# A change to a kernel

A Trainium2 kernel in raw Bass. Each change is traced through the code before it is run; then its result is given, and at the end why.

## The inputs

From the reference program:

~~~python
D_MODEL = 2048
BATCH = 1
SEQ = 256
DEPTH = 2
CHUNK = 64
N_A = DEPTH // 2
N_B = DEPTH - N_A
CONV_WIDTH = 31
SB_HEADS = 16
SB_HEAD_DIM = D_MODEL // SB_HEADS
Q_BLOCK = 128
PEER_HEADS = 8
N_KEYS = 128
N_EXPERTS = N_KEYS * N_KEYS
PEER_TOPK = 16
D_QUERY = 256
D_QHALF = D_QUERY // 2
TOKEN_BLOCK = 128
ALPHA = (2.0 * DEPTH) ** 0.25
DEEPNORM_BETA = (8.0 * DEPTH) ** -0.25
LN_EPS = 1e-5
kernel_name = "yoco_conformer_stickbreaking_peer"
_drawn_inputs = setup_inputs
def setup_inputs(seed: int = 0) -> dict:
    key = jax.random.key(seed)
    ks = jax.random.split(key, 20)
    D = D_MODEL
    f32 = jnp.float32
    nrm = lambda k, shape, scale: jax.random.normal(k, shape, f32) * scale
    return {
        "x": jax.random.normal(ks[0], (BATCH, SEQ, D), f32),
        "conv_w_in": nrm(ks[1], (N_A, D, 2 * D), D ** -0.5),
        "conv_b_in": nrm(ks[2], (N_A, 2 * D), 0.02),
        "conv_w_dw": nrm(ks[3], (N_A, CONV_WIDTH, 1, D), CONV_WIDTH ** -0.5),
        "conv_b_dw": nrm(ks[4], (N_A, D), 0.02),
        "conv_ln_g": 1.0 + nrm(ks[5], (N_A, D), 0.02),
        "conv_ln_b": nrm(ks[6], (N_A, D), 0.02),
        "conv_w_out": nrm(ks[7], (N_A, D, D), D ** -0.5 * DEEPNORM_BETA),
        "conv_b_out": nrm(ks[8], (N_A, D), 0.02),
        "attn_w_kv": jnp.concatenate([
            nrm(ks[9], (D, D), D ** -0.5),
            nrm(ks[10], (D, D), D ** -0.5 * DEEPNORM_BETA)], axis=1),
        "attn_w_q": nrm(ks[11], (N_B, D, D), D ** -0.5),
        "attn_w_o": nrm(ks[12], (N_B, D, D), D ** -0.5 * DEEPNORM_BETA),
        "peer_w_q": nrm(ks[13], (DEPTH, D, PEER_HEADS * D_QUERY), D ** -0.5),
        "peer_sub_keys": nrm(ks[14], (DEPTH, PEER_HEADS, 2, N_KEYS, D_QHALF), D_QHALF ** -0.5),
        "peer_u": nrm(ks[15], (DEPTH, N_EXPERTS, D), D ** -0.5),
        "peer_v": nrm(ks[16], (DEPTH, N_EXPERTS, D), DEEPNORM_BETA),
        "ln_g": 1.0 + nrm(ks[17], (DEPTH, 2, D), 0.02),
        "ln_b": nrm(ks[18], (DEPTH, 2, D), 0.02),
    }
def setup_inputs(seed=0):
    import zlib
    import numpy as np
    out = dict(_drawn_inputs(seed))
    spreads = {}
    factors = {}
    for name, (base, spread) in spreads.items():
        noise = np.random.default_rng([zlib.crc32(name.encode()), seed]).standard_normal(out[name].shape)
        drawn = base * np.exp(spread * noise) if base else spread * noise
        out[name] = __import__('jax').numpy.asarray(drawn.astype(out[name].dtype))
    for name, factor in factors.items():
        out[name] = (out[name] * factor).astype(out[name].dtype)
    return out
~~~

## The kernel

This version passes the check below. Parts that the changes do not touch are left out, as marked.

~~~python
from contextlib import ExitStack
import concourse.bass as bass
from concourse import mybir
F32 = mybir.dt.float32
F32R = mybir.dt.float32r
U32 = mybir.dt.uint32
F8 = mybir.dt.float8e4
ALU = mybir.AluOpType
ACT = mybir.ActivationFunctionType
AX_X = mybir.AxisListType.X
P = 128
LN_EPS = 1e-5
TOPK = 16
RING = 4
# ... lines 15 to 18 left out
BATCH = 4
# ... lines 20 to 30 left out
ROUTING = (("keys", 0, 0, 1), ("pairs", 0, 0, 1), ("keys", 0, 1, 2), ("pairs", 0, 1, 2), ("part", 0, 0, 2),
           ("keys", 1, 0, 2), ("keys", 0, 2, 4), ("pairs", 0, 2, 4), ("keys", 0, 4, 6), ("pairs", 0, 4, 6), ("part", 0, 2, 4),
           ("keys", 0, 6, 8), ("pairs", 0, 6, 8), ("logits", 0, 0, 8), ("part", 0, 4, 8), ("gate", 0, 0, 8),
           ("pairs", 1, 0, 2), ("keys", 1, 2, 4), ("pairs", 1, 2, 4),
           ("keys", 1, 4, 6), ("pairs", 1, 4, 6), ("keys", 1, 6, 8), ("pairs", 1, 6, 8),
           ("part", 1, 0, 4), ("logits", 1, 0, 8), ("part", 1, 4, 8), ("gate", 1, 0, 8))
PART_STEPS = 16
PAIR_ROWS = 4
# ... lines 39 to 44 stand in the diff
    _, S, D = x.shape
    KC = D // P
    TB = S // P
    W = conv_w_dw.shape[1]
    PAD = W - 1
    HEADS = D // P
    LAYERS, PH, _, NKEY, DQ = peer_sub_keys.shape
# ... lines 52 to 64 left out
    HALF = D // 2
# ... lines 66 to 75 left out
    def route_at(kind, tb, first):
        n = ROUTING.index(next(r for r in ROUTING if r[:3] == (kind, tb, first)))
        return sum(route_steps(r[0], r[3] - r[2]) for r in ROUTING[:n])
    def part_done(tb, first):
        return route_at("part", tb, first) + PART_STEPS
    ROUTE_STEPS = sum(route_steps(r[0], r[3] - r[2]) for r in ROUTING)
    Q = D // 512
    PANELS = 8
    assert TB == 2 and KC == 16 and Q == 4 and NKEY == P and DQ == P and HC == KC and EARLY == U_RING
# ... lines 85 to 91 stand in the diff
    U_OUT, U_WQ = first_half(P_OUT), [first_half(n) for n in P_WQ]
    U_K, U_V, U_Q, U_O = first_half(P_K), first_half(P_V), first_half(P_Q), first_half(P_O)
    TOKEN_MAJOR = (range(U_OUT, U_OUT + HALVES), range(U_V, U_V + HALVES), range(U_O, U_O + HALVES))
    with ExitStack() as ctx:
        def sb(name, shape, dt=F32):
            return ctx.enter_context(nc.sbuf_tensor(name, shape, dt))
        def sem(name):
            return ctx.enter_context(nc.semaphore(name))
        ps = ctx.enter_context(nc.psum_tensor("ps", [P, 8, 512], F32))
# ... lines 101 to 104 left out
        x_chan = sb("x_chan", [P, KC, S])
# ... lines 106 to 109 left out
        ident = sb("ident", [P, P])
# ... lines 111 to 115 left out
        NB_IN = 2 * KC
        vec_at = nc.sbuf_base
        vec = sb("vec", [P, NB_IN + 3 * KC])
        taps_at = nc.sbuf_base
        taps = sb("taps", [P, W * KC])
# ... lines 121 to 135 left out
        x_hi = nc.alloc_sbuf_tensor_at("x_hi", [P, KC, S], F32R, offset=x_chan_at)
        x_lo = nc.alloc_sbuf_tensor_at("x_lo", [P, KC, S], F32R, offset=work_at + 4 * 12288)
# ... lines 138 to 140 left out
        w_hi = nc.alloc_sbuf_tensor_at("w_hi", [P, 2, D], F32R, offset=ring_at + 4 * 2 * 2 * D)
        w_lo = nc.alloc_sbuf_tensor_at("w_lo", [P, 2, D], F32R, offset=ring_at + 4 * 3 * 2 * D)
# ... lines 143 to 153 left out
        def view(at, *shape):
            n = 1
            for d in shape:
                n *= d
            v = work[:, at:at + n]
            if len(shape) == 2:
                return v.rearrange("p (a b) -> p a b", a=shape[0])
            if len(shape) == 3:
                return v.rearrange("p (a b c) -> p a b c", a=shape[0], b=shape[1])
            return v
        conv = view(0, KC, S)
# ... lines 165 to 179 stand in the diff
        key_f = view(3072, HC, TOPK)
        best_s = view(3328, TB, PH, TOPK)
        best_j = view(3584, TB, PH, TOPK).bitcast(U32)
        score = view(4096, 2, TB, HC // 2 * NKEY)
        pair_s = view(17408, 2, PAIRS)
        u_chan = view(18432, 2, KC // 2, P)
        mean_ones = view(19500, P)
        pilot_ones = view(19700, P)
        iota_i = view(19900, P).bitcast(mybir.dt.int32)
        hot = view(16384, SLOTS // 2, TOPK)
        sk_raw = view(16384, HC, P)
        sk_t = view(8192, HC, P)
        k_t = view(0, HEADS, S)
        v_tok = view(4096, TB, D)
        q_t = view(8192, HEADS, S)
        AW = S + P
        att = view(16384, 5, AW)
# ... lines 197 to 206 stand in the diff
        row_x_placed = sem("row_x_placed")
        g_row = [sem(f"g_row{i}") for i in range(G_RING)]
        v_all = [sem(f"v_all{i}") for i in range(D_RING)]
        v_last = [sem(f"v_last{i}") for i in range(D_RING)]
        vec_t, vec_taken = sem("vec_t"), sem("vec_taken")
        xt_ready, xt_taken = sem("xt_ready"), sem("xt_taken")
# ... lines 213 to 218 left out
        proj = sem("proj")
        chunk_taken = sem("chunk_taken")
        sig_ready = sem("sig_ready")
        bank_claimed = sem("bank_claimed")
        x_biased, res_placed = sem("x_biased"), sem("res_placed")
        glu_done = sem("glu_done")
        conv_steps = sem("conv_steps")
        ch_stat, ch_steps, ch_act = sem("ch_stat"), sem("ch_steps"), sem("ch_act")
        shifted, squared = sem("shifted"), sem("squared")
# ... lines 228 to 255 left out
        act_tick = sem("act_tick")
# ... lines 257 to 261 left out
        v_tab = peer_v.rearrange("l e (c d) -> (l e c) d", c=2)
        def panel_chan(slot):
            return ring[:, slot, :].rearrange("p (c n) -> p c n", c=KC)
# ... lines 265 to 273 stand in the diff
                return panel_tok(slot)[:, m, :]
            return panel_chan(slot)[:, :, m * P:(m + 1) * P]
        def half_as(buf, u):
# ... lines 277 to 283 stand in the diff
            k = e % ROOMS
            return ln_rows[:, k, :] if k < 2 else work[:, 10240:10240 + D] if k == 2 else work[:, 18432:18432 + D]
        def query_bank(m):
# ... lines 287 to 333 left out
            return 2 * (r + 1)
        def divided(k):
            return next(7 + 2 * g for g, (first, last) in enumerate(CH_GROUPS) if first <= k < last)
# ... lines 337 to 343 stand in the diff
            for tb in range(TB):
# ... lines 345 to 352 stand in the diff
                for i, w in enumerate((ln_g, ln_b)):
                    sp.dma_start(ln_rows[:, i, :], w[n // 2, n % 2:n % 2 + 1, :].partition_broadcast(P)) \
# ... lines 355 to 365 stand in the diff
                sp.dma_start(vec_raw[at:at + KC, :], w.rearrange("l (r p) -> (l r) p", p=P)).then_inc(vec_loaded, 16)
            taps_by_row = conv_w_dw.rearrange("l w o (c p) -> (l w o c) p", p=P)
# ... lines 368 to 385 stand in the diff
                    to, src = panel_tok(local % 2), by_columns(w)[:, 2 * p:2 * p + 2, col:col + D]
                else:
                    to, src = panel_chan(local % 2), by_columns(w)[:, :, p * 256:p * 256 + 256]
                sp.dma_start(to, src).then_inc(panel[local % 2], 16)
            for p in range(PANELS):
                load_split(conv_w_out[0], P_OUT + p, p, True)
# ... lines 392 to 395 left out
            def load_v(layer):
                rows = peer_v[layer]
                full = NKEY // D_RING - 1
                sp.wait_ge(early_used, EARLY * (layer + 1))
                for k in range(D_RING):
                    sp.wait_ge(set_weighed, act_weighed(layer, (k + 1) * (ROUNDS // D_RING)))
                    sp.wait_ge(set_weighed_pool, pool_weighed(layer, (k + 1) * (ROUNDS // D_RING)))
                    sp.wait_ge(d_used, layer * NKEY + k + 1)
                    sp.dma_start(all_v[:, k, :], rows[k * P:(k + 1) * P, HALF:D]).then_inc(v_all[k], 16)
                with sp.Fori(1, full) as i:
                    for k in range(D_RING):
                        sp.wait_ge(d_used, i * D_RING + (layer * NKEY + k + 1))
                        sp.dma_start(all_v[:, k, :], rows[bass.ds(i * (D_RING * P) + k * P, P), HALF:D]).then_inc(v_all[k], 16)
# ... lines 409 to 433 left out
            for tb in range(TB):
                for half in range(2):
                    sp.wait_ge(ln_steps[3], row_done(3, tb, 2 * half + 1))
                    cols = slice(half * (D // 2), (half + 1) * (D // 2))
# ... lines 438 to 440 left out
        def _(pool):
            pool.memset(ones[:, :], 1.0).then_inc(consts, 1)
            pool.memset(mean_ones, 1.0 / D).then_inc(consts, 1)
            pool.memset(pilot_ones, 1.0 / (PILOT * P)).then_inc(consts, 1)
# ... lines 445 to 454 left out
            pool.tensor_scalar(alpha_ident[:, :], ident[:, :], ALPHA, None, ALU.mult).then_inc(consts, 1)
            def split_half(u):
                pool.wait_ge(w_rounded, u + 1)
                pool.wait_ge(proj, buffer_free(u))
                whole = u in TOKEN_MAJOR[0]
                for q in range(Q):
                    part = slice(q * 512, (q + 1) * 512) if whole else (slice(None), slice(q * Q, (q + 1) * Q))
                    last = pool.tensor_tensor(out=half_as(w_lo, u)[:, part] if whole else half_as(w_lo, u)[:, part[1], :],
                                              in0=raw_half(u)[:, part] if whole else raw_half(u)[:, part[1], :],
# ... lines 464 to 469 stand in the diff
                    cols = slice(q * 512, (q + 1) * 512)
                    pool.wait_ge(row_scaled, shared_row_done(n, q))
                    pool.tensor_tensor(out=x_tok[:, 0, cols], in0=x_tok[:, 0, cols], in1=ln_rows[:, 1, cols],
                                       op=ALU.add).then_inc(row_shifted, 1)
            for layer in range(LAYERS):
                pool.wait_ge(w_split, U_WQ[layer])
                shift_rows(2 * layer)
                def copy_numbers(half, tb, slots, copies):
                    pool.tensor_copy(index_now[:, half, :], index[:, tb, slots]).then_inc(index_copied, 1)
                    pool.wait_ge(index_copied, copies)
                    pool.sem_inc(pool_tick, 1)
                def issue(tile, half, s, landed_in):
                    pool.indirect_dma_start(
                        tile, None, u_tab, bass.IndirectOffsetOnAxis(ap=index_now[:, half, s:s + 1], axis=0)).then_inc(landed_in, 16)
                def gather_tile(half, s, turns, uses):
# ... lines 485 to 488 left out
                    pool.sem_inc(pool_tick, 1)
# ... lines 490 to 573 left out
                def gather_adds(half, first_slot, count, copies, n):
                    pool.tensor_copy(index_add[:, half, :, 0:count], index_v[:, :, first_slot]).then_inc(index_copied, 1)
                    pool.wait_ge(index_copied, copies)
                    pool.sem_inc(pool_tick, 1)
                    for k in range(TB * count):
                        pool.wait_ge(g_used, n + k)
                        pool.sem_inc(pool_tick, 1)
                        pool.indirect_dma_start(
                            add_tile(k), None, v_tab,
                            bass.IndirectOffsetOnAxis(ap=index_add[:, half, k % TB, k // TB:k // TB + 1], axis=0)).then_inc(g_row[k], 16)
                with pool.Fori(opened // 2, LOOP_ADDS // (2 * G_RING)) as i:
                    for half in range(2):
                        gather_adds(half, bass.ds(i * (2 * per) + half * per, per), per, i * 2 + (copied + half + 1),
# ... lines 587 to 589 left out
                if layer == 0:
                    pool.wait_ge(d_used, D_RING + NKEY)
                    pool.wait_ge(w_split, U_K)
                    for u in range(2):
# ... lines 594 to 601 stand in the diff
            pe.sem_inc(set_used, SETS)
            def turn_x(n):
                for tb in range(TB):
# ... lines 605 to 618 left out
            def multiply_chan(u, j):
# ... lines 620 to 622 left out
                mm.then_inc(proj, 1)
# ... lines 624 to 646 left out
            def split_tok(u0, hi, lo, ready, add, bank_free=None, taken=(), low_last=False):
                def multiply(k, tb):
                    for q in range(Q):
# ... lines 650 to 655 left out
                        for t, (w, xx) in enumerate(passes(k, u0 + k, hi, lo, None, slice(tb * P, (tb + 1) * P))):
                            mm = pe.matmul(ps[:, Q * tb + q, :], xx, w[:, q * 512:(q + 1) * 512],
                                           start=(not add and k == 0 and t == 0), stop=(k == KC - 1 and t == 2),
                                           skip_group_check=True)
                    return mm
                def multiply_low_last(k, tb):
                    products = list(passes(k, u0 + k, hi, lo, None, slice(tb * P, (tb + 1) * P)))
                    for t, (w, xx) in enumerate(products):
                        if t == 2 and tb == 0:
                            pe.wait_ge(w_split, u0 + k + 1)
                        for q in range(Q):
                            mm = pe.matmul(ps[:, Q * tb + q, :], xx, w[:, q * 512:(q + 1) * 512], start=False, stop=False,
                                           skip_group_check=True)
                    return mm
                def finish_high_first(k):
# ... lines 671 to 676 left out
                    w, xx = products[2]
# ... lines 678 to 682 left out
                for k in range(KC):
                    if low_last and k < KC - 2:
# ... lines 685 to 687 left out
                        multiply_low_last(k, 1).then_inc(proj, 1)
# ... lines 689 to 696 left out
                    if k < KC - 2:
                        multiply(k, 1).then_inc(proj, 1)
                mm.then_inc(first_sum, 1)
                for k in range(KC - 2, KC):
                    multiply(k, 1).then_inc(proj, 1)
            def residual(tb, q):
                return pe.matmul(ps[:, Q * tb + q, :], alpha_ident[:, :], x_tok[:, tb, q * 512:(q + 1) * 512],
                                 start=True, stop=True, skip_group_check=True)
            pe.wait_ge(consts, 9)
            turn_x(0)
            def claim(tb, q):
                ident_16 = ident[:, :].bitcast(mybir.dt.bfloat16)
                pe.matmul(ps[:, Q * tb + q, :], ident_16[:, 0:P], ident_16.unsqueeze(1).to_broadcast([P, 2, 2 * P]),
                          start=True, stop=True, skip_group_check=True).then_inc(bank_claimed, 1)
# ... lines 711 to 774 stand in the diff
                turn_x(1 + 2 * layer)
                def turn_keys():
                    pe.wait_ge(sk_loaded, 16 * (layer + 1))
                    for j in range(HC // 4):
                        pe.wait_ge(x_split, 16 * layer + Q + j + 1)
                        for c in range(4):
                            mm = pe.transpose(ps[:, Q + j, c * P:(c + 1) * P], sk_raw[:, 4 * j + c, :], ident[:, :])
# ... lines 782 to 791 left out
                def query_product(m, k, w, xx, start=False, stop=False):
                    return pe.matmul(ps[:, query_bank(m), 0:S], half_as(w, U_WQ[layer] + m)[:, k, :], xx[:, k, :], start=start, stop=stop,
                                     skip_group_check=True)
# ... lines 795 to 971 left out
            for t in range(-2, HEADS + 3):
# ... lines 973 to 1019 left out
                if 0 <= t - 1 < HEADS:
# ... lines 1021 to 1027 left out
                    pe.matmul(ps[:, b, S:AW], tri[:, :], soft[:, h % 3, S:AW], start=True, stop=True,
                              skip_group_check=True).then_inc(rest_ready, 1)
# ... lines 1030 to 1036 left out
        def _(act):
            act.sem_inc(chunk_taken, 8)
            act.sem_inc(mix_taken, 2)
            act.sem_inc(u_taken, 2)
            act.sem_inc(score_taken, 8)
            def take_x(n, tb):
# ... lines 1043 to 1050 stand in the diff
                    act.preload_act_table(ACT.Sqrt)
                v = lnv[:, tb, :]
                act.wait_ge(ln_steps[n], norm_at(n, tb) + 6 - early_banks(n))
                act.activation(v[:, 1:2], v[:, 0:1], ACT.Sqrt).then_inc(ln_act[n], 1)
            def scale_rows(n):
                act.wait_ge(ln_steps[n], norm_at(n, 0) + LN_HEAD)
                for q in range(Q):
                    act.activation(x_tok[:, 0, q * 512:(q + 1) * 512], ps[:, q, :], ACT.Copy,
                                   scale=lnv[:, 0, 2:3]).then_inc(row_scaled, 1)
            def round_half(u, whole_half_used=True):
                if u % 2 == 0:
                    n = P_OUT + u // 2
                    act.wait_ge(panel[n % 2], 16 * landed(n))
                if whole_half_used:
                    act.wait_ge(proj, buffer_free(u))
                act.activation(half_as(w_hi, u), raw_half(u), ACT.Copy).then_inc(w_rounded, 1)
            def exp_of(layer, tb):
                act.wait_ge(route[layer], route_at("logits", tb, 0) + 1)
# ... lines 1069 to 1115 stand in the diff
            act.preload_act_table(ACT.Silu)
            def swish(k):
                act.wait_ge(ch_steps, divided(k))
                act.activation(conv[:, k, :], conv[:, k, :], ACT.Silu, scale=vec[:, NB_IN + KC + k:NB_IN + KC + k + 1],
                               bias=vec[:, NB_IN + 2 * KC + k:NB_IN + 2 * KC + k + 1]).then_inc(ch_act, 1)
                act.wait_ge(ch_act, 2 * k + 2)
                act.activation(x_hi[:, k, :], conv[:, k, :], ACT.Copy).then_inc(ch_act, 1)
# ... lines 1123 to 1128 left out
            def peer(layer):
# ... lines 1130 to 1186 left out
                def weigh_hot(i, step, off, b):
                    for k in range(BATCH):
                        last = act.activation(hot_1[:, b, k, :], hot_1[:, b, k, :], ACT.Copy,
                                              scale=by_slot[:, 0, 2, bass.ds(i * (2 * BATCH * step) + ((2 * off + b) * BATCH + k), 1)])
# ... lines 1191 to 1248 left out
                def weigh_set(i, m):
                    act.wait_ge(set_used, i * SETS + (layer * ROUNDS * SETS + m + 1))
                    for k in range(PAIR):
                        token = i * (SETS * PAIR) + m * PAIR + k
                        last = act.activation(hot_set[:, m, 0, k, :], hot_8[:, token, :], ACT.Copy,
                                              scale=by_slot[:, 1, 2, token:token + 1])
# ... lines 1255 to 1300 left out
            for t in range(-1, HEADS + 3):
# ... lines 1302 to 1311 left out
                if 0 <= t - 3:
                    h = t - 3
                    act.wait_ge(o_ready, h + 1)
                    act.activation(o_hi[:, h, :], ps[:, 4 + h % 2, 0:S], ACT.Copy).then_inc(o_copied, 1)
                if 0 <= t < HEADS:
                    h = t
                    act.wait_ge(z_abs, h + 1)
                    act.activation(soft[:, h % 3, :], soft[:, h % 3, :], ACT.Exp, scale=-1.0).then_inc(z_log, 1)
                    act.wait_ge(z_log, 2 * h + 1)
                    act.activation(soft[:, h % 3, :], soft[:, h % 3, :], ACT.Ln, bias=1.0).then_inc(z_log, 1)
                if t + 1 < HEADS:
# ... lines 1323 to 1326 left out
                    act.activation(att[:, h % 5, :], ps[:, h % 2, 0:AW], ACT.Copy).then_inc(z_copied, 1)
# ... lines 1328 to 1330 left out
        @block.vector
        def _(dve):
            dve.sem_inc(u_used, ND)
# ... lines 1334 to 1340 stand in the diff
                for c in range(2):
                    cols = slice(c * HALF, (c + 1) * HALF)
# ... lines 1343 to 1396 stand in the diff
            dve.wait_ge(conv_steps, tap_at(KC // 2))
# ... lines 1398 to 1404 stand in the diff
                dve.tensor_tensor(out=half_as(w_lo, u), in0=raw_half(u), in1=half_as(w_hi, u).bitcast(F32),
                                  op=ALU.subtract).then_inc(w_split, 1)
            def split_part(u, c):
                cols = slice(c * HALF, (c + 1) * HALF)
                return dve.tensor_tensor(out=half_as(w_lo, u)[:, cols], in0=raw_half(u)[:, cols],
                                         in1=half_as(w_hi, u)[:, cols].bitcast(F32), op=ALU.subtract)
            dve.wait_ge(w_rounded, U_OUT + 1)
            dve.wait_ge(proj, buffer_free(U_OUT))
            split_part(U_OUT, 0)
            dve.wait_ge(ch_stat, 2)
            dve.tensor_copy(ch_mean, ps[:, 7, 0:S]).then_inc(ch_steps, 1)
            dve.wait_ge(ch_steps, 2)
# ... lines 1417 to 1423 stand in the diff
                c = conv[:, first:last, :]
                dve.tensor_tensor(out=c, in0=c, in1=ch_mean.unsqueeze(1).to_broadcast([P, last - first, S]), op=ALU.subtract).then_inc(ch_steps, 1)
            def divide(g):
                first, last = CH_GROUPS[g]
                dve.wait_ge(ch_steps, divided(first) - 1)
                c = conv[:, first:last, :]
                dve.tensor_tensor(out=c, in0=c, in1=ch_rstd[:, 0:1, :].to_broadcast([P, last - first, S]), op=ALU.mult).then_inc(ch_steps, 1)
            dve.wait_ge(shifted, KC)
            dve.wait_ge(squared, KC)
            centre(0)
            dve.wait_ge(ch_act, 1)
            dve.reciprocal(ch_rstd[:, 0, :], ch_rstd[:, 1, :]).then_inc(ch_steps, 1)
            divide(0)
            def conv_low(k):
                dve.wait_ge(ch_act, 2 * k + 3)
                dve.tensor_tensor(out=conv_lo[:, k, :], in0=conv[:, k, :], in1=x_hi[:, k, :].bitcast(F32),
                                  op=ALU.subtract).then_inc(conv_split, 1)
# ... lines 1441 to 1463 left out
            def norm(n, tb, wait_bank):
# ... lines 1465 to 1476 left out
                for c in range(2):
                    cols = slice(c * HALF, (c + 1) * HALF)
# ... lines 1479 to 1486 left out
                for q in range(Q):
                    cols = slice(q * 512, (q + 1) * 512)
# ... lines 1489 to 1876 left out
~~~

## The check

Each version is built for the chip and then run in the instruction-level simulator with its race detector on. The run must end, and the outputs must be finite and agree with the reference within bounds. A version can fail by a data race, a semaphore race, a deadlock, NaN or inf, wrong values, a read of memory that it has not written, or a refusal by the build. The simulator fills memory that was never written with NaN and refuses most reads of bytes that still belong to an earlier tile.

## Change 1, to the kernel above

~~~diff
--- before.py
+++ after.py
@@ -39,6 +39,7 @@
 PAIR_COLS = 4
 PAIRS = PAIR_ROWS * TOPK + (TOPK - PAIR_ROWS) * PAIR_COLS
 PILOT = 4
+PE_TAPS = 2
 CH_GROUPS = ((0, 1), (1, 4), (4, 8), (8, 12), (12, 16))
 def build(nc, x, conv_w_in, conv_b_in, conv_w_dw, conv_b_dw, conv_ln_g, conv_ln_b, conv_w_out, conv_b_out,
           attn_w_kv, attn_w_q, attn_w_o, peer_w_q, peer_sub_keys, peer_u, peer_v, ln_g, ln_b, out):
@@ -85,7 +86,8 @@
     P_OUT, P_WQ = 2 * PANELS, [3 * PANELS, 8 * PANELS]
     P_K, P_V, P_Q, P_O = 4 * PANELS, 5 * PANELS, 6 * PANELS, 7 * PANELS
     HALVES = 2 * PANELS
-    CHUNK_STEPS = W + 2
+    DVE_TAPS = W - PE_TAPS
+    CHUNK_STEPS = DVE_TAPS + 2
     def first_half(n):
         return 2 * (n - P_OUT)
     IN_HALVES = 2 * P_OUT
@@ -165,15 +167,17 @@
         squares = view(4096, KC, S)
         sig = view(8192, 2, S)
         hpad = view(8704, 2, PAD + S)
-        tap_c = view(9820, 2, W)
         ch_rstd = view(9900, 2, S)
-        pilot = view(12288 + 1200, S)
-        ch_mean = view(12288 + 1500, S)
-        ch_msq = view(12288 + 1800, S)
-        acc_c = view(14400, 2, 2, S)
+        pilot = view(9300, S)
+        ch_mean = view(11300, S)
+        ch_msq = view(11600, S)
+        part_1 = view(18960, S)
+        part_2 = view(19230, S)
+        conv_pair = view(0, 2, KC * S).rearrange("p a (c s) -> p a c s", c=KC)
+        tap_diag = view(18432, 2, PE_TAPS * P).rearrange("p a (w n) -> p a w n", w=PE_TAPS)
         vec_raw = view(10500, P)
         taps_raw = view(10700, 4, P)
-        bias_row = view(11300, D)
+        bias_row = view(4096, D)
         q_now = view(0, 8, S)
         key_s = view(2048, TB, HC, TOPK)
         key_i = view(2560, TB, HC, TOPK).bitcast(U32)
@@ -197,10 +201,12 @@
         soft = view(16384 + 5 * AW, 3, AW)
         consts = sem("consts")
         x_loaded = [sem(f"x_loaded{i}") for i in range(TB)]
-        first_part = [[sem(f"first_part{i}{j}") for j in range(4)] for i in range(RING // 2)]
         vec_loaded, bias_loaded = sem("vec_loaded"), sem("bias_loaded")
         rows_loaded, sk_loaded, stored = sem("rows_loaded"), sem("sk_loaded"), sem("stored")
-        panel = [sem(f"panel{i}") for i in range(RING)]
+        panel = [sem(f"panel{i}") for i in range(2)]
+        in_panel = [sem(f"in_panel{i}") for i in range(4)]
+        in_x_split, in_rounded, in_split = sem("in_x_split"), sem("in_rounded"), sem("in_split")
+        in_hi_used, diag_made, part_sum = sem("in_hi_used"), sem("diag_made"), sem("part_sum")
         u_row = [sem(f"u_row{i}") for i in range(U_RING)]
         early_row = [sem(f"early_row{i}") for i in range(ROOMS)]
         early_used = sem("early_used")
@@ -265,9 +271,7 @@
         def panel_tok(slot):
             return ring[:, slot, :].rearrange("p (c n) -> p c n", c=2)
         def landed(n):
-            if n < P_OUT:
-                return n // RING + 1
-            return P_OUT // RING + (n - P_OUT) // 2 + 1
+            return (n - P_OUT) // 2 + 1
         def raw_half(u):
             slot, m = (u // 2) % 2, u % 2
             if any(u in r for r in TOKEN_MAJOR):
@@ -277,7 +281,11 @@
             v = buf[:, u % 2, :]
             return v if any(u in r for r in TOKEN_MAJOR) else v.rearrange("p (c n) -> p c n", c=KC)
         def buffer_free(u):
-            return max(IN_HALVES, IN_HALVES + u - 1)
+            return IN_HALVES + u - 1
+        def in_raw(u):
+            return panel_chan(u // 2 % 2)[:, :, u % 2 * P:(u % 2 + 1) * P]
+        def in_half(buf, u):
+            return buf[:, u % 2, :].rearrange("p (c n) -> p c n", c=KC)
         def u_tile(s):
             return ring[:, s // 2, (s % 2) * D:(s % 2 + 1) * D]
         def early_tile(e):
@@ -337,7 +345,7 @@
         def add_sum(tb):
             return ps[:, Q * tb:Q * tb + Q // 2, :].rearrange("p a b -> p (a b)")
         def tap_at(c):
-            return (c + 2) * CHUNK_STEPS if c < KC // 2 else (KC // 2 + 2) * CHUNK_STEPS + (c - KC // 2) * (CHUNK_STEPS - 1)
+            return 1 + (c * CHUNK_STEPS if c < KC // 2 else KC // 2 * CHUNK_STEPS + (c - KC // 2) * (CHUNK_STEPS - 1))
         block = ctx.enter_context(nc.Block())
         @block.sync
         def _(sp):
@@ -345,8 +353,6 @@
                 sp.dma_start(x_tok[:, tb, :], x[0, tb * P:(tb + 1) * P, :]).then_inc(x_loaded[tb], 16)
             def by_columns(w):
                 return w.rearrange("(c p) n -> p c n", p=P)
-            def load_chan(w, n, col):
-                sp.dma_start(panel_chan(n % RING), by_columns(w)[:, :, col:col + 256]).then_inc(panel[n % RING], 16)
             def load_rows(n):
                 if n and n % 2 == 0:
                     sp.wait_ge(ln_steps[n - 1], norm_done(n - 1))
@@ -355,11 +361,11 @@
                       .then_inc(rows_loaded, 16)
             def load_keys(layer):
                 sp.dma_start(sk_raw, peer_sub_keys[layer].rearrange("h c k d -> k (h c) d")).then_inc(sk_loaded, 16)
-            w_in = conv_w_in[0]
-            for n in range(RING // 2):
-                for j in range(4):
-                    rows = slice(4 * j, 4 * j + 4)
-                    sp.dma_start(panel_chan(n)[:, rows, :], by_columns(w_in)[:, rows, n * D:n * D + 256]).then_inc(first_part[n][j], 16)
+            def load_in(c):
+                src = conv_w_in[0].rearrange("(c p) (g n) -> p c g n", p=P, g=2)[:, :, :, c * P:(c + 1) * P]
+                for g in range(2):
+                    sp.dma_start(panel_chan(c % 2)[:, :, g * P:(g + 1) * P], src[:, :, g, :]).then_inc(in_panel[2 * (c % 2) + g], 16)
+            load_in(0)
             sp.dma_start(vec_raw[0:NB_IN, :], conv_b_in.rearrange("l (r p) -> (l r) p", p=P)).then_inc(vec_loaded, 16)
             for i, w in enumerate((conv_b_dw, conv_ln_g, conv_ln_b)):
                 at = NB_IN + i * KC
@@ -368,18 +374,15 @@
             RT = W * KC // 4
             sp.dma_start(taps_raw[0:RT, :, :], taps_by_row.rearrange("(r q) p -> q r p", q=RT)).then_inc(vec_loaded, 16)
             sp.dma_start(bias_row, conv_b_out[0:1, :].partition_broadcast(P)).then_inc(bias_loaded, 16)
-            for n in range(RING // 2, RING):
-                load_chan(w_in, n, (n % 2) * D + (n // 2) * 256)
+            load_in(1)
             load_keys(0)
-            with sp.Fori(1, 2 * PANELS // RING) as i:
-                for s in range(RING):
-                    sp.wait_ge(proj, 2 * RING * i + (2 * s - 2 * RING + (2 if s % 2 else 3)))
-                    sp.dma_start(panel_chan(s), by_columns(w_in)[:, :, bass.ds(i * 512 + ((s % 2) * D + (s // 2) * 256), 256)]) \
-                      .then_inc(panel[s], 16)
+            for c in range(2, KC):
+                sp.wait_ge(in_split, 2 * (c - 1))
+                load_in(c)
             def load_split(w, n, p, token_major=False, col=0):
                 local = n - P_OUT
                 if local < 2:
-                    sp.wait_ge(proj, IN_HALVES - 5 + local)
+                    sp.wait_ge(in_split, IN_HALVES - 2 + 2 * local)
                 elif n >= P_K + 2 or n < P_K:
                     sp.wait_ge(w_split, 2 * (local - 1))
                 if token_major:
@@ -464,6 +467,15 @@
                                               in1=(half_as(w_hi, u)[:, part] if whole else half_as(w_hi, u)[:, part[1], :]).bitcast(F32),
                                               op=ALU.subtract)
                 last.then_inc(w_split, 1)
+            for u in range(IN_HALVES):
+                pool.wait_ge(in_rounded, u + 1)
+                if u >= 2:
+                    pool.wait_ge(proj, u - 1)
+                for q in range(Q):
+                    ks = slice(q * Q, (q + 1) * Q)
+                    last = pool.tensor_tensor(out=in_half(w_lo, u)[:, ks, :], in0=in_raw(u)[:, ks, :],
+                                              in1=in_half(w_hi, u)[:, ks, :].bitcast(F32), op=ALU.subtract)
+                last.then_inc(in_split, 1)
             def shift_rows(n):
                 pool.wait_ge(rows_loaded, 32 * (n + 1))
                 for q in range(Q):
@@ -594,8 +606,6 @@
                         split_half(U_K + u)
         @block.tensor
         def _(pe):
-            for n in range(RING // 2):
-                pe.sem_inc(panel[n], 16)
             pe.sem_inc(d_used, D_RING)
             pe.sem_inc(u_turned, 2 * NT)
             pe.sem_inc(h_steps, 2)
@@ -711,64 +721,77 @@
             def biased(tb, q):
                 pe.matmul(ps[:, Q * tb + q, :], ident[:, :], x_tok[:, tb, q * 512:(q + 1) * 512],
                           start=True, stop=True, skip_group_check=True)
-            def hidden_bank(i, bank, opening=False):
-                pe.wait_ge(glu_done, i * 4 + (bank + 1))
-                for kind in range(2):
-                    panel_now = 2 * (bank // 2) + kind
-                    if bank % 2 == 0 and not opening:
-                        pe.wait_ge(panel[panel_now], i * 16 + 16)
-                    for k in range(KC):
-                        if opening and k % 4 == 0:
-                            pe.wait_ge(first_part[kind][k // 4], 16)
-                            pe.wait_ge(xt_taken, KC // 4 * (TB - 1) + k // 4 + 1)
-                        mm = pe.matmul(ps[:, bank, kind * S:(kind + 1) * S],
-                                       panel_chan(panel_now)[:, k, (bank % 2) * P:(bank % 2 + 1) * P],
-                                       x_chan[:, k, :], start=(k == 0), stop=(k == KC - 1))
-                    mm.then_inc(proj, 1)
-            def hidden(first, last):
-                with pe.Fori(first, last) as i:
-                    for bank in range(4):
-                        hidden_bank(i, bank)
-            hidden_bank(0, 0, True)
-            pe.wait_ge(vec_loaded, 16 * 5)
-            nv = NB_IN + 3 * KC
+            def hidden_half(u):
+                bank, cols = u // 2 % 4, slice(u % 2 * S, (u % 2 + 1) * S)
+                pe.wait_ge(in_rounded, u + 1)
+                for k in range(KC):
+                    for xx in (x_hi, x_lo):
+                        mm = pe.matmul(ps[:, bank, cols], in_half(w_hi, u)[:, k, :], xx[:, k, :],
+                                       start=(k == 0 and xx is x_hi), stop=False)
+                mm.then_inc(in_hi_used, 1)
+            def hidden_low(u):
+                bank, cols = u // 2 % 4, slice(u % 2 * S, (u % 2 + 1) * S)
+                pe.wait_ge(in_split, u + 1)
+                for k in range(KC):
+                    mm = pe.matmul(ps[:, bank, cols], in_half(w_lo, u)[:, k, :], x_hi[:, k, :], start=False, stop=(k == KC - 1))
+                mm.then_inc(proj, 1)
+            def chunk_done(c):
+                if c < KC // 2:
+                    pe.wait_ge(conv_steps, tap_at(c + 1))
+                else:
+                    pe.wait_ge(shifted, c + 1)
+            def diagonal_taps(c):
+                pe.wait_ge(glu_done, 4 + c + 1)
+                pe.wait_ge(diag_made, c + 1)
+                if c >= 2:
+                    chunk_done(c - 2)
+                for n in range(PE_TAPS):
+                    w = DVE_TAPS + n
+                    mm = pe.matmul(ps[:, Q + c % 2, 0:S], tap_diag[:, c % 2, n, :], hpad[:, c % 2, w:w + S],
+                                   start=(n == 0), stop=(n == PE_TAPS - 1))
+                mm.then_inc(part_sum, 1)
             pe.wait_ge(xt_taken, KC // 4 * TB)
-            pe.transpose(ps[:, 6, 0:nv], vec_raw[0:nv, :], ident[0:nv, 0:nv]).then_inc(vec_t, 1)
-            RT = W * KC // 4
-            for r in range(4):
-                mm = pe.transpose(ps[:, 7, r * RT:(r + 1) * RT], taps_raw[0:RT, r, :], ident[0:RT, 0:RT])
-            mm.then_inc(vec_t, 1)
-            for q in range(2):
-                claim(1, q)
-            for bank in range(1, 4):
-                hidden_bank(0, bank)
-            hidden(1, 2)
-            pe.wait_ge(conv_steps, tap_at(PILOT))
-            pe.wait_ge(vec_taken, 2)
-            for k in range(PILOT):
-                mm = pe.matmul(ps[:, 7, 0:S], pilot_ones, conv[:, k, :], start=(k == 0), stop=(k == PILOT - 1))
-            mm.then_inc(ch_stat, 1)
-            hidden(2, 4)
+            pe.wait_ge(in_x_split, KC // 4 * TB)
+            for c in range(KC):
+                pe.wait_ge(glu_done, c + 1)
+                hidden_half(2 * c)
+                hidden_low(2 * c)
+                hidden_half(2 * c + 1)
+                if c:
+                    diagonal_taps(c - 1)
+                hidden_low(2 * c + 1)
+                if c == 0:
+                    pe.wait_ge(vec_loaded, 16 * 5)
+                    nv = NB_IN + 3 * KC
+                    pe.transpose(ps[:, 6, 0:nv], vec_raw[0:nv, :], ident[0:nv, 0:nv]).then_inc(vec_t, 1)
+                    RT = W * KC // 4
+                    for r in range(4):
+                        mm = pe.transpose(ps[:, 7, r * RT:(r + 1) * RT], taps_raw[0:RT, r, :], ident[0:RT, 0:RT])
+                    mm.then_inc(vec_t, 1)
+                if c == KC // 2 - 1:
+                    pe.wait_ge(conv_steps, tap_at(PILOT))
+                    pe.wait_ge(vec_taken, 2)
+                    for k in range(PILOT):
+                        mm = pe.matmul(ps[:, 7, 0:S], pilot_ones, conv[:, k, :], start=(k == 0), stop=(k == PILOT - 1))
+                    mm.then_inc(ch_stat, 1)
             for q in range(3):
                 pe.wait_ge(glu_done, KC + q + 1)
                 claim(0, q)
+            diagonal_taps(KC - 1)
+            claim(0, 3)
             pe.wait_ge(ch_steps, 1)
             for n in range(KC):
-                if n == 4:
-                    pe.wait_ge(glu_done, KC + 4)
-                    claim(0, 3)
                 pe.wait_ge(shifted, n + 1)
-                mm = pe.matmul(ps[:, 7, 0:S], mean_ones, conv[:, n, :], start=(n == 0), stop=(n == KC - 1), skip_group_check=True)
+                pe.wait_ge(squared, n + 1)
+                mm = pe.matmul(ps[:, 7, :], mean_ones, conv_pair[:, :, n, :], start=(n == 0), stop=(n == KC - 1), skip_group_check=True)
                 if n == KC - 1:
-                    mm.then_inc(ch_stat, 1)
-                pe.wait_ge(squared, n + 1)
-                mm = pe.matmul(ps[:, 6, 0:S], mean_ones, squares[:, n, :], start=(n == 0), stop=(n == KC - 1), skip_group_check=True)
-            mm.then_inc(ch_stat, 1)
-            pe.wait_ge(ch_steps, 2)
+                    mm.then_inc(ch_stat, 2)
+                if n >= KC - 2:
+                    claim(1, n - (KC - 2))
             pe.wait_ge(x_biased, 2 * TB)
+            biased(1, 2)
+            pe.wait_ge(ch_steps, 4)
             biased(1, 3)
-            pe.wait_ge(ch_steps, 4)
-            biased(1, 2)
             pe.wait_ge(res_placed, 6)
             split_tok(U_OUT, x_hi, conv_lo, lambda k: pe.wait_ge(conv_split, k + 1), True, None, (), True)
             def peer(layer):
@@ -1043,8 +1066,7 @@
                 for j in range(Q):
                     b = Q * tb + j
                     act.wait_ge(xt_ready, 8 * n + b + 1)
-                    to = x_hi if n else x_chan
-                    act.activation(to[:, 4 * j:4 * j + 4, tb * P:(tb + 1) * P],
+                    act.activation(x_hi[:, 4 * j:4 * j + 4, tb * P:(tb + 1) * P],
                                    ps[:, b, :].rearrange("p (a b) -> p a b", a=4), ACT.Copy).then_inc(xt_taken, 1)
             def norm(n, tb):
                 if tb == 0:
@@ -1069,47 +1091,60 @@
                 act.activation(logits[:, :, :], logits[:, :, :], ACT.Exp).then_inc(route_exp, 1)
             take_x(0, 0)
             take_x(0, 1)
-            act.wait_ge(vec_t, 1)
-            act.activation(vec[:, :], ps[:, 6, 0:NB_IN + 3 * KC], ACT.Copy).then_inc(vec_taken, 1)
-            act.wait_ge(vec_t, 2)
-            act.activation(taps[:, :], ps[:, 7, 0:W * KC], ACT.Copy).then_inc(vec_taken, 1)
-            act.wait_ge(vec_taken, 2)
-            def gate_bias(at):
-                return vec[:, bass.ds(at, 1)] if not isinstance(at, int) else vec[:, at:at + 1]
-            def gate_of(i, b):
-                act.wait_ge(proj, i * 8 + (2 * b + 2))
-                act.sem_inc(act_tick, 1)
-                act.wait_ge(glu_done, i * 4 + (b + 3))
-                act.sem_inc(act_tick, 1)
-                act.activation(sig[:, b % 2, :], ps[:, b, S:2 * S], ACT.Sigmoid,
-                               bias=gate_bias(i * 4 + (KC + b))).then_inc(sig_ready, 1)
+            def round_in(u):
+                act.wait_ge(in_panel[u % 4], 16 * (u // 4 + 1))
+                if u >= 2:
+                    act.wait_ge(in_hi_used, u - 1)
+                    act.wait_ge(in_split, u - 1)
+                act.activation(in_half(w_hi, u), in_raw(u), ACT.Copy).then_inc(in_rounded, 1)
+            def gate_of(c):
+                act.wait_ge(proj, 2 * c + 2)
+                act.wait_ge(glu_done, c + 3)
+                act.activation(sig[:, c % 2, :], ps[:, c % 4, S:2 * S], ACT.Sigmoid, bias=vec[:, KC + c:KC + c + 1]).then_inc(sig_ready, 1)
+            def make_diagonals(c):
+                if c >= 2:
+                    act.wait_ge(part_sum, c - 1)
+                for n in range(PE_TAPS):
+                    at = (DVE_TAPS + n) * KC + c
+                    last = act.activation(tap_diag[:, c % 2, n, :], ident[:, :], ACT.Copy, scale=taps[:, at:at + 1])
+                last.then_inc(diag_made, 1)
             def square(k, count):
                 act.wait_ge(shifted, k + count)
                 act.activation(squares[:, k:k + count, :], conv[:, k:k + count, :], ACT.Square).then_inc(squared, count)
-            with act.Fori(0, KC // 4 - 1) as i:
-                for b in range(4):
-                    gate_of(i, b)
             def place_residual(tb, q):
                 act.wait_ge(x_biased, 2 * TB)
-                act.wait_ge(bank_claimed, 2 + q + 1 if tb == 0 else q + 1)
+                act.wait_ge(bank_claimed, Q * tb + q + 1)
                 act.activation(ps[:, Q * tb + q, :], x_tok[:, tb, q * 512:(q + 1) * 512], ACT.Copy).then_inc(res_placed, 1)
-            for q in range(2):
-                square(4 * q, 4)
-            for q in range(2):
-                place_residual(1, q)
-            for b in range(4):
-                gate_of(KC // 4 - 1, b)
-                if b == 0:
-                    square(KC - 8, 1)
-                    square(KC - 7, 1)
-                square(KC - 6 + b, 1)
+            for u in range(2):
+                round_in(u)
+            for c in range(KC):
+                if c < KC - 1:
+                    round_in(2 * c + 2)
+                if c == 0:
+                    act.wait_ge(vec_t, 1)
+                    act.activation(vec[:, :], ps[:, 6, 0:NB_IN + 3 * KC], ACT.Copy).then_inc(vec_taken, 1)
+                    act.wait_ge(vec_t, 2)
+                    act.activation(taps[:, :], ps[:, 7, 0:W * KC], ACT.Copy).then_inc(vec_taken, 1)
+                    act.wait_ge(vec_taken, 2)
+                gate_of(c)
+                make_diagonals(c)
+                if c < KC - 1:
+                    round_in(2 * c + 3)
+                if c in (KC // 2 + 2, KC // 2 + 3):
+                    square(4 * (c - KC // 2 - 2), 4)
+                if c > KC // 2 + 3:
+                    square(c - 4, 1)
+            square(KC - 4, 1)
             for q in range(3):
                 place_residual(0, q)
+            square(KC - 3, 1)
             for u in range(2):
                 round_half(U_OUT + u)
             place_residual(0, 3)
-            for k in range(KC - 2, KC):
-                square(k, 1)
+            square(KC - 2, 1)
+            place_residual(1, 0)
+            square(KC - 1, 1)
+            place_residual(1, 1)
             act.preload_act_table(ACT.Sqrt)
             act.wait_ge(ch_steps, 4)
             act.activation(ch_rstd[:, 1, :], ch_rstd[:, 0, :], ACT.Sqrt).then_inc(ch_act, 1)
@@ -1334,7 +1369,14 @@
             dve.sem_inc(h_taken, NT)
             dve.sem_inc(g_used, G_RING)
             dve.sem_inc(glu_done, 4)
-            dve.memset(hpad[:, :, 0:PAD], 0.0).then_inc(conv_steps, 2 * CHUNK_STEPS)
+            dve.memset(hpad[:, :, 0:PAD], 0.0).then_inc(conv_steps, 1)
+            for tb in range(TB):
+                for j in range(Q):
+                    b = Q * tb + j
+                    dve.wait_ge(xt_taken, b + 1)
+                    part = (slice(None), slice(4 * j, 4 * j + 4), slice(tb * P, (tb + 1) * P))
+                    dve.tensor_tensor(out=x_lo[part], in0=ps[:, b, :].rearrange("p (a b) -> p a b", a=4),
+                                      in1=x_hi[part].bitcast(F32), op=ALU.subtract).then_inc(in_x_split, 1)
             dve.wait_ge(bias_loaded, 16)
             dve.wait_ge(xt_ready, KC // 4 * TB)
             for tb in range(TB):
@@ -1343,54 +1385,42 @@
                     dve.scalar_tensor_tensor(out=x_tok[:, tb, cols], in0=x_tok[:, tb, cols], scalar=ALPHA,
                                              in1=bias_row[:, cols], op0=ALU.mult, op1=ALU.add).then_inc(x_biased, 1)
             dve.wait_ge(vec_taken, 2)
-            taps_by = taps[:, :].rearrange("p (w c) -> p w c", c=KC)
-            def column(at):
-                return vec[:, bass.ds(at, 1)] if not isinstance(at, int) else vec[:, at:at + 1]
-            def gated(i, b, to):
-                dve.wait_ge(sig_ready, i * 4 + (b + 1))
-                dve.scalar_tensor_tensor(out=to, in0=ps[:, b, 0:S], scalar=column(i * 4 + b),
-                                         in1=sig[:, b % 2, :], op0=ALU.add, op1=ALU.mult).then_inc(glu_done, 1)
-            def chunk_of(i, b):
-                return conv[:, bass.ds(i * 4 + b, 1), :].rearrange("p a b -> p (a b)")
-            def taps_of(i, b):
-                dve.tensor_copy(tap_c[:, b % 2, :], taps_by[:, :, bass.ds(i * 4 + b, 1)].rearrange("p w c -> p (w c)")) \
-                   .then_inc(conv_steps, 1)
-            def chunk_taps(i, b, at, with_pilot):
-                e = b % 2
+            def tap(w, c):
+                return taps[:, w * KC + c:w * KC + c + 1]
+            def convolve(c):
+                e = c % 2
                 pad = hpad[:, e, :]
-                dve.wait_ge(conv_steps, at + 1)
-                dve.wait_ge(glu_done, i * 4 + (4 + b + 1))
-                dve.tensor_scalar(acc_c[:, e, 0, :], pad[:, 0:S], tap_c[:, e, 0:1],
-                                  column(i * 4 + (NB_IN + b)), ALU.mult, ALU.add).then_inc(conv_steps, 1)
-                if with_pilot:
-                    dve.scalar_tensor_tensor(out=acc_c[:, e, 1, :], in0=pad[:, 1:1 + S], scalar=tap_c[:, e, 1:2],
-                                             in1=pilot, op0=ALU.mult, op1=ALU.subtract).then_inc(conv_steps, 1)
+                sums = [ps[:, 6, 0:S], ps[:, 6, S:2 * S]]
+                at = tap_at(c)
+                dve.wait_ge(sig_ready, c + 1)
+                if c >= 2:
+                    dve.wait_ge(part_sum, c - 1)
+                dve.scalar_tensor_tensor(out=pad[:, PAD:], in0=ps[:, c % 4, 0:S], scalar=vec[:, c:c + 1],
+                                         in1=sig[:, e, :], op0=ALU.add, op1=ALU.mult).then_inc(glu_done, 1)
+                dve.wait_ge(glu_done, 4 + c + 1)
+                if c <= KC // 2:
+                    dve.wait_ge(conv_steps, at)
                 else:
-                    dve.tensor_scalar(acc_c[:, e, 1, :], pad[:, 1:1 + S], tap_c[:, e, 1:2], None, ALU.mult).then_inc(conv_steps, 1)
-                for w in range(2, W):
-                    dve.wait_ge(conv_steps, at + w)
-                    dve.scalar_tensor_tensor(out=acc_c[:, e, w % 2, :], in0=pad[:, w:w + S], scalar=tap_c[:, e, w:w + 1],
-                                             in1=acc_c[:, e, w % 2, :], op0=ALU.mult, op1=ALU.add).then_inc(conv_steps, 1)
-                dve.wait_ge(conv_steps, at + W + 1)
-                return dve.tensor_tensor(out=chunk_of(i, b), in0=acc_c[:, e, 0, :], in1=acc_c[:, e, 1, :], op=ALU.add)
-            def convolve(first, last):
-                with dve.Fori(first, last) as i:
-                    for b in range(4):
-                        at = i * (4 * CHUNK_STEPS) + tap_at(b)
-                        dve.wait_ge(conv_steps, i * (4 * CHUNK_STEPS) + (tap_at(b) - CHUNK_STEPS))
-                        taps_of(i, b)
-                        gated(i, b, hpad[:, b % 2, PAD:])
-                        chunk_taps(i, b, at, False).then_inc(conv_steps, 1)
-            def convolve_last():
-                for c in range(KC // 2, KC):
-                    i, b = c // 4, c % 4
-                    dve.wait_ge(conv_steps, tap_at(c - 1))
-                    if c >= KC // 2 + 2:
-                        dve.wait_ge(shifted, c - 1)
-                    taps_of(i, b)
-                    gated(i, b, hpad[:, b % 2, PAD:])
-                    chunk_taps(i, b, tap_at(c), True).then_inc(shifted, 1)
-            convolve(0, 2)
+                    dve.wait_ge(shifted, c)
+                dve.tensor_scalar(sums[0], pad[:, 0:S], tap(0, c), None, ALU.mult).then_inc(conv_steps, 1)
+                if c < KC // 2:
+                    dve.tensor_scalar(sums[1], pad[:, 1:1 + S], tap(1, c), None, ALU.mult).then_inc(conv_steps, 1)
+                else:
+                    dve.scalar_tensor_tensor(out=sums[1], in0=pad[:, 1:1 + S], scalar=tap(1, c), in1=pilot,
+                                             op0=ALU.mult, op1=ALU.subtract).then_inc(conv_steps, 1)
+                for w in range(2, DVE_TAPS):
+                    dve.wait_ge(conv_steps, at + w - 1)
+                    to = part_1 if w == DVE_TAPS - 2 else sums[w % 2]
+                    dve.scalar_tensor_tensor(out=to, in0=pad[:, w:w + S], scalar=tap(w, c), in1=sums[w % 2],
+                                             op0=ALU.mult, op1=ALU.add).then_inc(conv_steps, 1)
+                dve.wait_ge(conv_steps, at + DVE_TAPS)
+                dve.scalar_tensor_tensor(out=part_2, in0=sums[0], scalar=vec[:, NB_IN + c:NB_IN + c + 1], in1=part_1,
+                                         op0=ALU.add, op1=ALU.add).then_inc(conv_steps, 1)
+                dve.wait_ge(conv_steps, at + DVE_TAPS + 1)
+                dve.wait_ge(part_sum, c + 1)
+                return dve.tensor_tensor(out=conv[:, c, :], in0=part_2, in1=ps[:, Q + e, 0:S], op=ALU.add)
+            for c in range(KC // 2):
+                convolve(c).then_inc(conv_steps, 1)
             dve.wait_ge(ch_stat, 1)
             dve.tensor_copy(pilot, ps[:, 7, 0:S]).then_inc(ch_steps, 1)
             dve.wait_ge(ch_steps, 1)
@@ -1398,7 +1428,8 @@
             for q in range(2):
                 c = conv[:, 4 * q:4 * q + 4, :]
                 dve.tensor_tensor(out=c, in0=c, in1=pilot.unsqueeze(1).to_broadcast([P, 4, S]), op=ALU.subtract).then_inc(shifted, 4)
-            convolve_last()
+            for c in range(KC // 2, KC):
+                convolve(c).then_inc(shifted, 1)
             def split_half(u):
                 dve.wait_ge(w_rounded, u + 1)
                 dve.wait_ge(proj, buffer_free(u))
@@ -1417,7 +1448,7 @@
             dve.tensor_tensor(out=ch_msq, in0=ch_mean, in1=ch_mean, op=ALU.mult).then_inc(ch_steps, 1)
             dve.wait_ge(ch_steps, 3)
             dve.wait_ge(ch_stat, 3)
-            dve.scalar_tensor_tensor(out=ch_rstd[:, 0, :], in0=ps[:, 6, 0:S], scalar=LN_EPS, in1=ch_msq,
+            dve.scalar_tensor_tensor(out=ch_rstd[:, 0, :], in0=ps[:, 7, S:2 * S], scalar=LN_EPS, in1=ch_msq,
                                      op0=ALU.add, op1=ALU.subtract).then_inc(ch_steps, 1)
             def centre(g):
                 first, last = CH_GROUPS[g]
~~~

### Trace

1. Hunks in order.
   - `PE_TAPS = 2` is added. `DVE_TAPS` = 29 and `CHUNK_STEPS` = 31.
   - Work views move: `pilot`, `ch_mean`, `ch_msq`, `bias_row`. New views are `part_1`, `part_2`, `conv_pair`, `tap_diag`.
   - Semaphores: `first_part` goes, `panel` shrinks to 2, seven new names are added.
   - `landed`, `buffer_free`, `in_raw`, `in_half` and `tap_at` change.
   - SP: `load_in` through ring slots 0 and 1.
   - Pool: 32 splits into `w_lo`.
   - PE: hidden product in three passes, diagonal taps in banks 4 and 5, merged statistics in bank 7, new claim order.
   - ACT: `round_in`, `gate_of`, `make_diagonals`, reordered squares and residuals.
   - DVE: `x_lo`, `convolve`, variance read from bank 7.

2. Space in `work`, in floats: conv 0-4096, squares 4096-8192, sig to 8704, hpad to 9276, pilot 9300-9556, ch_rstd 9900-10412, vec_raw 10500-10628, taps_raw 10700-11212, ch_mean 11300-11556, ch_msq 11600-11856, x_lo 12288-16384, sk_raw 16384-18432, tap_diag 18432-18944, part_1 18960-19216, part_2 19230-19486, mean_ones 19500. `bias_row` 4096-6144 lies under another live name, squares. Its readers increment `x_biased` on DVE, and the first square waits `shifted`, which DVE increments much later in its strict FIFO. No clash. Semaphores: 8 + 2 removed, 4 + 6 added, so the total stays level.

3. Input panels. Do the DMA reloads overtake readers? `load_in(c)` waits `in_split` 2(c-1). For c = 2 that is 2, so halves 0 and 1 are split; for c = 15 it is 28, halves 0 to 27, and slot 1 last held 26 and 27. Half u waits `in_panel[u % 4]` at 16*(u//4+1): u = 31 is semaphore 3, value 128, the eighth load. One load per semaphore is in flight. `load_split` local 0 waits 30 and local 1 waits 32, which free slots 0 and 1. `landed` starts at 1 with fresh `panel` semaphores, and the removed PE `sem_inc(panel[n], 16)` fits that.

4. Weight buffers. `round_in(u)` waits `in_hi_used` u-1 and `in_split` u-1, covering PE and Pool readers of half u-2. Pool waits `proj` u-1, covering `hidden_low(u-2)`. At the end `buffer_free(0)` = 31 covers half 30 and `buffer_free(1)` = 32 covers half 31. `proj` gets exactly 32 increments.

5. x split. ACT copies bank b to `x_hi`, then DVE waits `xt_taken` b+1 before reading bank b, so the two never share a bank. PE waits `in_x_split` 8 before bank 0 is rewritten. Closed. The product is w_hi*x_hi + w_hi*x_lo + w_lo*x_hi, the three-term form.

6. Accumulation bits. The Trainium skill's PSUM page says `first_mm` clears the whole bank's bits on the quadrants written. Half 2c closes with `hidden_low(2c)` before `hidden_half(2c+1)` starts in the same bank; the interleaved diagonal matmuls use banks 4 and 5. No open partial sum is cleared.

7. DVE tap counts. Chunk 0 begins with `conv_steps` 1 from the memset. Tap w ends at `at`+w+1; tap w waits `at`+w-1, which is tap w-2. Tap 27 writes `part_1` from sums[1]; tap 28 leaves sums[0] at `at`+29, the value `part_2` waits for. The final add waits `at`+30 and makes 31. For chunks from 8 the last increment goes to `shifted`, so tap_at(9) = 249+30 = 279, correct. Chunk 9 waits `shifted` 9, chunk 8's end. Each DVE instruction has at most one PSUM tensor input: sums against pad or `part_1`, bank 4/5 against `part_2`.

8. Diagonal taps. Chunk c needs `glu_done` 4+c+1 and `diag_made` c+1, plus chunk c-2 consumed. `tap_at(c+1)` is the end of chunk c below 8, `shifted` c+1 above. The index (29+n)*16+c matches the tap layout, and the rhs begins at column 29+n. Column 29 is zero padding from the DVE memset, earlier in DVE's FIFO than the awaited GLU. hpad reuse waits `part_sum` c-1, diagonal reuse likewise. ACT reads `ident` after `vec_t`, which follows PE's `consts` wait.

9. Is there a cycle? PE trip c = 0: half 0, low 0, half 1, low 1, transposes. ACT rounds 0, 1, then 2 after `in_hi_used` 1, then gates chunk 0 on `proj` 2 and rounds 3. PE trip 1 takes half 3 after that, then diagonal 0, needing DVE's GLU 0. For trip 9, diagonal 8 needs DVE past the pilot: `ch_stat` 1 came at PE trip 7, and convolve 7's part came at trip 8. ACT's `square(0,4)` at trip 10 waits `shifted` 4, already reachable. ACT trip 12's `square(8,1)` needs convolve 8, fed by PE trip 9. ACT rounds the next halves before each square, so PE is not starved. No cycle.

10. Tail. Claims in order: banks 0, 1, 2 on `glu_done` 17, 18, 19; then diagonal 15, whose `glu_done` 20 frees bank 3; then bank 3. Claims 5 and 6 fall at n = 14, 15, after `shifted` 15, 16, so banks 4 and 5 have been read. ACT runs square 14, residual (1,0), square 15, residual (1,1); PE needs squared 15 before claim 5 and 16 before claim 6, so the order meets. Bank 6 is free by `shifted` 16. Bank 7 waits `ch_steps` 4, after both reads. `res_placed` reaches 6.

11. Statistics. `conv_pair[:, :, n, :]` is [128, 2, 256] into 512 columns, conv then squares, the shape `claim` already uses. `ch_stat` goes 1 to 3, meeting waits 2 and 3. DVE's `ps[:, 7, S:2 * S]` is the mean square. Pilot is subtracted by tap 1 in late chunks and by the shift in early ones.

12. Left-out lines place `conv_lo` and may use removed helper names; nothing printed shows a conflict. The riskiest access is PE reading padding column 29 and the hpad reuse; `glu_done` in DVE FIFO order and `dve.wait_ge(part_sum, c - 1)` close it. No fault was found, so the forecast is a pass.

Verdict before the run: it passes the check (chance of passing: 83 in 100).

### Result

The version passed the check. It also gave the right result on a Trainium2 chip.

## Why change 1 passed

A near version was refused by the build:

~~~text
AssertionError: scalar_tensor_tensor: in0 and in1 cannot both be in PSUM; an instruction reads at most one non-scalar input from PSUM (copy one to SBUF first)
  line 1902, in kernel: build(nc, *args, out)
  line 1364, in build: @block.vector
  line 1420, in _: convolve(c).then_inc(conv_steps, 1)
  line 1414, in convolve: dve.scalar_tensor_tensor(out=sums[0], in0=sums[0], scalar=vec[:, NB_IN + c:NB_IN + c + 1], in1=sums[1],
~~~

From that version to this one:

~~~diff
--- before.py
+++ after.py
@@ -172,4 +172,6 @@
         ch_mean = view(11300, S)
         ch_msq = view(11600, S)
+        part_1 = view(18960, S)
+        part_2 = view(19230, S)
         conv_pair = view(0, 2, KC * S).rearrange("p a (c s) -> p a c s", c=KC)
         tap_diag = view(18432, 2, PE_TAPS * P).rearrange("p a (w n) -> p a w n", w=PE_TAPS)
@@ -1409,12 +1411,13 @@
                 for w in range(2, DVE_TAPS):
                     dve.wait_ge(conv_steps, at + w - 1)
-                    dve.scalar_tensor_tensor(out=sums[w % 2], in0=pad[:, w:w + S], scalar=tap(w, c), in1=sums[w % 2],
+                    to = part_1 if w == DVE_TAPS - 2 else sums[w % 2]
+                    dve.scalar_tensor_tensor(out=to, in0=pad[:, w:w + S], scalar=tap(w, c), in1=sums[w % 2],
                                              op0=ALU.mult, op1=ALU.add).then_inc(conv_steps, 1)
                 dve.wait_ge(conv_steps, at + DVE_TAPS)
-                dve.scalar_tensor_tensor(out=sums[0], in0=sums[0], scalar=vec[:, NB_IN + c:NB_IN + c + 1], in1=sums[1],
+                dve.scalar_tensor_tensor(out=part_2, in0=sums[0], scalar=vec[:, NB_IN + c:NB_IN + c + 1], in1=part_1,
                                          op0=ALU.add, op1=ALU.add).then_inc(conv_steps, 1)
                 dve.wait_ge(conv_steps, at + DVE_TAPS + 1)
                 dve.wait_ge(part_sum, c + 1)
-                return dve.tensor_tensor(out=conv[:, c, :], in0=sums[0], in1=ps[:, Q + e, 0:S], op=ALU.add)
+                return dve.tensor_tensor(out=conv[:, c, :], in0=part_2, in1=ps[:, Q + e, 0:S], op=ALU.add)
             for c in range(KC // 2):
                 convolve(c).then_inc(conv_steps, 1)
~~~

It holds because every new vector instruction in `convolve` takes at most one tensor input from PSUM. The change moves the two running sums from the SBUF view `acc_c` to bank 6, `sums = [ps[:, 6, 0:S], ps[:, 6, S:2 * S]]`. Taps 2 to 28 pair `pad` in SBUF with one sum. Joining the two sums is where this could most easily break.

Two lines prevent it. `to = part_1 if w == DVE_TAPS - 2 else sums[w % 2]` sends tap 27, the last odd tap, to SBUF. The join then reads `in0=sums[0]` and `in1=part_1` into `part_2`, so the final add reads only `ps[:, Q + e, 0:S]` from PSUM.

The near version joined `in0=sums[0]` with `in1=sums[1]`, and the builder's message names exactly that instruction: "an instruction reads at most one non-scalar input from PSUM". Its final add, `sums[0]` with bank 4 or 5, breaks the same rule, but the build stopped before reaching it. The Trainium skill's PSUM page gives the rule too: with two such inputs trn2 reads the second as zeros and reports nothing. The near version's effect on a chip is not run. In the kernel before the change, `acc_c` in SBUF protected the corresponding add.

The trace in hindsight. The forecast was right. Step 7 decided it: "Each DVE instruction has at most one PSUM tensor input", checked for the taps, the join and the final add. Its counts recompute: tap 27 goes to `part_1`, tap 28 reaches `at` + 29, the join makes `at` + 30, and `tap_at(9)` is 249 + 30 = 279.

Step 12 named the padding column and `hpad` reuse as the riskiest access, although the near version failed at the join that step 7 closes. Its doubt about `conv_lo` and removed helper names rested on left-out lines; the build and both runs settle it for this version.

To carry over. When a change moves vector accumulators from SBUF to PSUM, list the tensor inputs of each instruction that reads them, above all the one that joins two partial sums, and check that at most one is in PSUM.
